# Dry-run recording of buffer lifetimes and the placement of SBUF ring tiles and PSUM banks computed from them

A Trainium2 kernel in Tile, reviewed for correctness before it was run.

## The reference

~~~python
import jax, jax.numpy as jnp
from jax import lax
import numpy as np
D_MODEL = 1024
BATCH = 1
SEQ = 1024
DEPTH = 1
CHUNK = 64
GMLP_BLOCK = 128
GMLP_GROUPS = 4
GMLP_GROUP_WIDTH = 128
GMLP_WIDTH = GMLP_GROUPS * GMLP_GROUP_WIDTH
MLA_HEADS = 8
QK_NOPE_DIM = 64
QK_ROPE_DIM = 32
QK_HEAD_DIM = QK_NOPE_DIM + QK_ROPE_DIM
V_HEAD_DIM = 64
Q_LORA_RANK = 256
KV_LORA_RANK = 128
MLA_WIDTH = MLA_HEADS * V_HEAD_DIM
MIX_WIDTH = GMLP_WIDTH + MLA_WIDTH
ROPE_THETA = 10000.0
Q_BLOCK = 128
IN_PROJ_OFFSETS = (512, 1024, 1280, 1408)
IN_PROJ_WIDTH = 1440
FFN_HIDDEN = 2816
RMS_EPS = 1e-6
kernel_name = "hybrid_gmlp_mla_macaron_block"
def rmsnorm(x, g):
    xf = x.astype(jnp.float32)
    y = xf * lax.rsqrt(jnp.mean(xf * xf, axis=-1, keepdims=True) + RMS_EPS)
    return (y * g.astype(jnp.float32)).astype(x.dtype)
def swiglu(h, w_gate, w_up, w_down):
    return (jax.nn.silu(h @ w_gate) * (h @ w_up)) @ w_down
def rope_tables(positions):
    inv_freq = ROPE_THETA ** (-jnp.arange(0, QK_ROPE_DIM, 2, dtype=jnp.float32) / QK_ROPE_DIM)
    ang = positions.astype(jnp.float32)[..., None] * inv_freq
    return jnp.cos(ang)[:, :, None, :], jnp.sin(ang)[:, :, None, :]
def apply_rope(x, cos, sin):
    xf = x.astype(jnp.float32)
    half = QK_ROPE_DIM // 2
    x1, x2 = xf[..., :half], xf[..., half:]
    return jnp.concatenate([x1 * cos - x2 * sin, x2 * cos + x1 * sin], axis=-1).astype(x.dtype)
def gmlp_mixer(u, v, v_norm, w_s, b_s):
    B, S, _ = u.shape
    nb = S // GMLP_BLOCK
    u = jax.nn.gelu(u)
    v = rmsnorm(jax.nn.gelu(v).reshape(B, S, GMLP_GROUPS, GMLP_GROUP_WIDTH), v_norm)
    v = v.reshape(B, nb, GMLP_BLOCK, GMLP_GROUPS, GMLP_GROUP_WIDTH)
    pos = jnp.arange(GMLP_BLOCK)
    mask = (pos[None, :] // CHUNK) <= (pos[:, None] // CHUNK)
    w = jnp.where(mask[None], w_s, jnp.zeros_like(w_s))
    mixed = jnp.einsum('gij,bnjgc->bnigc', w, v) + b_s.T[None, None, :, :, None]
    return u * mixed.reshape(B, S, GMLP_WIDTH)
def block_causal_attention(q, k, v):
    B, S, H, Dq = q.shape
    nqb = S // Q_BLOCK
    q_blocks = (q * (Dq ** -0.5)).reshape(B, nqb, Q_BLOCK, H, Dq).transpose(1, 0, 2, 3, 4)
    k_chunk = jnp.arange(S) // CHUNK
    def one_block(args):
        qb, idx = args
        q_chunk = (idx * Q_BLOCK + jnp.arange(Q_BLOCK)) // CHUNK
        mask = k_chunk[None, :] <= q_chunk[:, None]
        s = jnp.einsum('bqhd,bkhd->bhqk', qb, k).astype(jnp.float32)
        s = jnp.where(mask[None, None], s, -1e30)
        p = jax.nn.softmax(s, axis=-1).astype(v.dtype)
        return jnp.einsum('bhqk,bkhd->bqhd', p, v)
    out = lax.map(one_block, (q_blocks, jnp.arange(nqb)))
    return out.transpose(1, 0, 2, 3, 4).reshape(B, S, H, v.shape[-1])
def mla_mixer(c_q, c_kv, k_rope, cos, sin, q_latent_norm, w_uq, kv_latent_norm, w_ukv,
              q_head_norm, k_head_norm):
    B, S, _ = c_q.shape
    q = (rmsnorm(c_q, q_latent_norm) @ w_uq).reshape(B, S, MLA_HEADS, QK_HEAD_DIM)
    kv = (rmsnorm(c_kv, kv_latent_norm) @ w_ukv).reshape(B, S, MLA_HEADS, QK_NOPE_DIM + V_HEAD_DIM)
    k_nope, v = kv[..., :QK_NOPE_DIM], kv[..., QK_NOPE_DIM:]
    k_r = jnp.broadcast_to(k_rope[:, :, None, :], (B, S, MLA_HEADS, QK_ROPE_DIM))
    k = jnp.concatenate([k_nope, k_r], axis=-1)
    q = rmsnorm(q, q_head_norm)
    k = rmsnorm(k, k_head_norm)
    q = jnp.concatenate([q[..., :QK_NOPE_DIM], apply_rope(q[..., QK_NOPE_DIM:], cos, sin)], axis=-1)
    k = jnp.concatenate([k[..., :QK_NOPE_DIM], apply_rope(k[..., QK_NOPE_DIM:], cos, sin)], axis=-1)
    out = block_causal_attention(q, k, v)
    return out.reshape(B, S, MLA_WIDTH)
def setup_inputs(seed: int = 0) -> dict:
    key = jax.random.key(seed)
    ks = jax.random.split(key, 32)
    f32 = jnp.float32
    def w(k, shape, fan_in):
        return jax.random.normal(k, shape, f32) * (fan_in ** -0.5)
    def gain(k, shape):
        return 1.0 + 0.01 * jax.random.normal(k, shape, f32)
    L = DEPTH
    x = jax.random.normal(ks[0], (BATCH, SEQ, D_MODEL), f32)
    offsets = jax.random.randint(ks[1], (BATCH, 1), 0, 64, dtype=jnp.int32) * CHUNK
    positions = (offsets + jnp.arange(SEQ, dtype=jnp.int32)[None, :]).astype(jnp.int32)
    return {
        "x": x,
        "positions": positions,
        "ffn1_norm": gain(ks[2], (L, D_MODEL)),
        "ffn1_w_gate": w(ks[3], (L, D_MODEL, FFN_HIDDEN), D_MODEL),
        "ffn1_w_up": w(ks[4], (L, D_MODEL, FFN_HIDDEN), D_MODEL),
        "ffn1_w_down": w(ks[5], (L, FFN_HIDDEN, D_MODEL), FFN_HIDDEN),
        "mix_norm": gain(ks[6], (L, D_MODEL)),
        "w_in": w(ks[7], (L, D_MODEL, IN_PROJ_WIDTH), D_MODEL),
        "gmlp_v_norm": gain(ks[8], (L, GMLP_GROUPS, GMLP_GROUP_WIDTH)),
        "gmlp_w_s": w(ks[9], (L, GMLP_GROUPS, GMLP_BLOCK, GMLP_BLOCK), GMLP_BLOCK),
        "gmlp_b_s": gain(ks[10], (L, GMLP_GROUPS, GMLP_BLOCK)),
        "q_latent_norm": gain(ks[11], (L, Q_LORA_RANK)),
        "w_uq": w(ks[12], (L, Q_LORA_RANK, MLA_HEADS * QK_HEAD_DIM), Q_LORA_RANK),
        "kv_latent_norm": gain(ks[13], (L, KV_LORA_RANK)),
        "w_ukv": w(ks[14], (L, KV_LORA_RANK, MLA_HEADS * (QK_NOPE_DIM + V_HEAD_DIM)), KV_LORA_RANK),
        "q_head_norm": gain(ks[15], (L, QK_HEAD_DIM)),
        "k_head_norm": gain(ks[16], (L, QK_HEAD_DIM)),
        "gmlp_out_norm": gain(ks[17], (L, GMLP_WIDTH)),
        "mla_out_norm": gain(ks[18], (L, MLA_WIDTH)),
        "w_out": w(ks[19], (L, MIX_WIDTH, D_MODEL), MIX_WIDTH),
        "ffn2_norm": gain(ks[20], (L, D_MODEL)),
        "ffn2_w_gate": w(ks[21], (L, D_MODEL, FFN_HIDDEN), D_MODEL),
        "ffn2_w_up": w(ks[22], (L, D_MODEL, FFN_HIDDEN), D_MODEL),
        "ffn2_w_down": w(ks[23], (L, FFN_HIDDEN, D_MODEL), FFN_HIDDEN),
        "final_norm": gain(ks[24], (L, D_MODEL)),
    }
def reference(x, positions, ffn1_norm, ffn1_w_gate, ffn1_w_up, ffn1_w_down, mix_norm, w_in,
              gmlp_v_norm, gmlp_w_s, gmlp_b_s, q_latent_norm, w_uq, kv_latent_norm, w_ukv,
              q_head_norm, k_head_norm, gmlp_out_norm, mla_out_norm, w_out,
              ffn2_norm, ffn2_w_gate, ffn2_w_up, ffn2_w_down, final_norm):
    cos, sin = rope_tables(positions)
    o1, o2, o3, o4 = IN_PROJ_OFFSETS
    for l in range(DEPTH):
        x = x + 0.5 * swiglu(rmsnorm(x, ffn1_norm[l]), ffn1_w_gate[l], ffn1_w_up[l], ffn1_w_down[l])
        h = rmsnorm(x, mix_norm[l]) @ w_in[l]
        u, v = h[..., :o1], h[..., o1:o2]
        c_q, c_kv, k_rope = h[..., o2:o3], h[..., o3:o4], h[..., o4:]
        y_a = gmlp_mixer(u, v, gmlp_v_norm[l], gmlp_w_s[l], gmlp_b_s[l])
        y_b = mla_mixer(c_q, c_kv, k_rope, cos, sin, q_latent_norm[l], w_uq[l],
                        kv_latent_norm[l], w_ukv[l], q_head_norm[l], k_head_norm[l])
        y = jnp.concatenate([rmsnorm(y_a, gmlp_out_norm[l]), rmsnorm(y_b, mla_out_norm[l])], axis=-1)
        x = x + y @ w_out[l]
        x = x + 0.5 * swiglu(rmsnorm(x, ffn2_norm[l]), ffn2_w_gate[l], ffn2_w_up[l], ffn2_w_down[l])
        x = rmsnorm(x, final_norm[l])
    return x
_first_inputs = setup_inputs
def setup_inputs(seed=0):
    import zlib
    import numpy as np
    out = dict(_first_inputs(seed))
    spreads = {}
    factors = {'ffn1_norm': 8.0,
     'mix_norm': 5.593,
     'gmlp_v_norm': 64.0,
     'gmlp_b_s': 64.0,
     'q_latent_norm': 8.0,
     'kv_latent_norm': 19.948,
     'q_head_norm': 8.0,
     'k_head_norm': 8.0,
     'gmlp_out_norm': 64.0,
     'mla_out_norm': 64.0,
     'ffn2_norm': 48.358,
     'final_norm': 32.431}
    for name, (base, spread) in spreads.items():
        noise = np.random.default_rng([zlib.crc32(name.encode()), seed]).standard_normal(out[name].shape)
        drawn = base * np.exp(spread * noise) if base else spread * noise
        out[name] = __import__('jax').numpy.asarray(drawn.astype(out[name].dtype))
    for name, factor in factors.items():
        out[name] = (out[name] * factor).astype(out[name].dtype)
    return out
_narrow_inputs = setup_inputs
def setup_inputs(seed=0):
    out = dict(_narrow_inputs(seed))
    wider = {'gmlp_v_norm': 10.75,
     'gmlp_b_s': 8.99,
     'gmlp_out_norm': 7.16,
     'mla_out_norm': 7.13,
     'ffn2_norm': 4.7,
     'final_norm': 6.43}
    for name, times in wider.items():
        mean = out[name].mean()
        out[name] = (mean + times * (out[name] - mean)).astype(out[name].dtype)
    return out
_drawn_inputs = setup_inputs
def setup_inputs(seed=0):
    import zlib
    import numpy as np
    out = dict(_drawn_inputs(seed))
    spreads = {}
    factors = {}
    for name, (base, spread) in spreads.items():
        noise = np.random.default_rng([zlib.crc32(name.encode()), seed]).standard_normal(out[name].shape)
        drawn = base * np.exp(spread * noise) if base else spread * noise
        out[name] = __import__('jax').numpy.asarray(drawn.astype(out[name].dtype))
    for name, factor in factors.items():
        out[name] = (out[name] * factor).astype(out[name].dtype)
    return out
~~~

## The kernel before

This version deadlocked:

~~~text
DeadlockException: Deadlock detected!
Tile wT4l_b1_15974 (needed by I-15976, InstTensorTensor from kernel.py::448) is waiting for a slot of tag 'ring_69_4403' of pool 'sb' (bufs=1); live tiles on the bytes of that tag's free slots: gf_15635, wB21_b5_14866.
Tile ssf5_15937 (needed by I-15940, InstActivation from kernel.py::968) is waiting for a slot of tag 'ring_69_4376' of pool 'sb' (bufs=1); live tiles on the bytes of that tag's free slots: o4_15924.
Tile aA22h_b1_15964 (needed by I-15968, InstTensorCopy from kernel.py::439) is waiting for a slot of tag 'ring_69_4395' of pool 'sb' (bufs=1); live tiles on the bytes of that tag's free slots: o6_15945.
Tile jf61_15950 (needed by I-15951, InstActivation from kernel.py::968) is waiting for a slot of tag 'ring_69_4386' of pool 'sb' (bufs=1); live tiles on the bytes of that tag's free slots: o5_15935.
If tiles on the same bytes must be live at the same time, give one of them other bytes, for example with offset= or a larger ring window.
  line 1005, in kernel: with tile.TileContext(nc, schedule_with_timeline_sim=True) as tc:
~~~

Parts that the change does not touch are left out, as marked.

~~~python
from contextlib import ExitStack
from fractions import Fraction
import numpy as np
import concourse.bass as bass
import concourse.tile as tile
from concourse import mybir
from concourse.masks import make_identity
F32 = mybir.dt.float32
F32R = mybir.dt.float32r
BF16 = mybir.dt.bfloat16
I32 = mybir.dt.int32
AF = mybir.ActivationFunctionType
ALU = mybir.AluOpType
AX = mybir.AxisListType
PSUM = bass.MemoryType.PSUM
DRAM = bass.MemoryType.DRAM
P = 128
D = 1024
KD = D // P
S = 1024
NT = S // P
FH = 2816
NF = FH // P
GW = 512
H = 8
DN, DR, DV = 64, 32, 64
DQ = DN + DR
QL, KL = 256, 128
LAT = QL + KL + DR
LATS = ((0, QL), (QL, QL + KL), (QL + KL, LAT))
EPS = 1e-6
QSCALE = float(np.float32(DQ) ** np.float32(-0.5))
INV_FREQ = [float(f) for f in np.float32(10000.0) ** (-np.arange(0, DR, 2, dtype=np.float32) / np.float32(DR))]
TWO_PI = Fraction("6.28318530717958647692528676655900576839433879875021")
MAGIC = 12582912.0
PI_F = 3.1415925
def pieces(value, bits, count):
    out = []
    for _ in range(count):
        e = 0
        a = abs(value)
        while a >= 2:
            a /= 2
            e += 1
        while a < 1:
            a *= 2
            e -= 1
        unit = Fraction(2) ** (e - bits + 1)
        p = round(value / unit) * unit
        out.append(float(p))
        value -= p
    return out
def f(ap):
    return ap.bitcast(F32)
class View:
    __slots__ = ("buf",)
    def __init__(self, buf):
        self.buf = buf
    def __getitem__(self, index):
        return self
    def _same(self, *args, **kwargs):
        return self
    rearrange = bitcast = unsqueeze = to_broadcast = _same
class Recorder:
    def __init__(self, dry, step):
        self.dry, self.step = dry, step
    def __getattr__(self, name):
        def issue(*args, **kwargs):
            d = self.dry
            d.clock += self.step
            for v in (*args, *kwargs.values()):
                if isinstance(v, View) and v.buf is not None:
                    if v.buf[1] is None:
                        v.buf[1] = d.clock
                    v.buf[2] = d.clock
        return issue
class Dry:
    def __init__(self):
        self.clock, self.bufs = 0.0, {"sb": [], "ps": []}
        self.vector = self.scalar = self.gpsimd = self.sync = Recorder(self, 0.01)
        self.tensor = Recorder(self, 1.0)
    def take(self, space, shape, name, dt=F32):
        b = [int(np.prod(shape[1:])), None, None, name]
        self.bufs[space].append(b)
        return View(b)
    def const(self, shape, name, dt=F32):
        return View(None)
    small = dram = const
    def identity(self, ap):
        pass
GRAIN = 128
REACH = 160.0
def place(bufs, blocks, grain):
    n = len(bufs)
    size = [-(-b[0] // grain) for b in bufs]
    first = np.array([-1.0 if b[1] is None else b[1] for b in bufs])
    last = np.array([-1.0 if b[2] is None else b[2] for b in bufs])
    reach = np.full(n, REACH)
    order = sorted((i for i in range(n) if bufs[i][1] is not None),
                   key=lambda i: (-size[i] * (last[i] - first[i] + 30.0), i))
    for _ in range(60):
        at, left = placed(order, size, first, last, reach, blocks)
        if left is None:
            return at.tolist()
        reach[(first <= last[left]) & (last >= first[left])] *= 0.6
    raise MemoryError(f"no room for {bufs[left]}")
def placed(order, size, first, last, reach, blocks):
    at = np.full(len(size), -1)
    done = np.zeros(len(size), bool)
    for i in order:
        near = np.flatnonzero(done & (first <= last[i] + reach[i]) & (last >= first[i] - reach[i]))
        room = np.full(blocks, reach[i])
        for j in near:
            gap = max(first[i] - last[j], first[j] - last[i])
            s = room[at[j]:at[j] + size[j]]
            np.minimum(s, gap if gap > 0 else -1.0, out=s)
        w = np.lib.stride_tricks.sliding_window_view(room, size[i]).min(axis=1)
        best = w.max()
        if best <= 0:
            return at, i
        at[i] = np.flatnonzero(w == best)[0]
        done[i] = True
    return at, None
class Real:
    def __init__(self, ctx, tc, dry, floats):
        nc = self.nc = tc.nc
        self.vector, self.scalar, self.gpsimd, self.sync, self.tensor = nc.vector, nc.scalar, nc.gpsimd, nc.sync, nc.tensor
        self.at = {"sb": place(dry.bufs["sb"], floats // GRAIN, GRAIN), "ps": place(dry.bufs["ps"], 8, 1)}
        self.sizes = {k: [b[0] for b in v] for k, v in dry.bufs.items()}
        self.made = {"sb": 0, "ps": 0}
        psum = ctx.enter_context(tc.tile_pool(name="psum", bufs=1, space=PSUM))
        self.drams = ctx.enter_context(tc.tile_pool(name="dram", bufs=1, space=DRAM))
        self.consts = ctx.enter_context(tc.tile_pool(name="cp", bufs=1))
        self.smalls = ctx.enter_context(tc.tile_pool(name="sp", bufs=6))
        pool = ctx.enter_context(tc.tile_pool(name="sb", bufs=1))
        self.floats, self.ring, self.end, self.gaps = floats, pool.ring(4 * floats), 0, 0
        self.banks = psum.tile([P, 8 * 512], F32, name="psum")
    def skip(self, floats):
        if floats > 0:
            self.gaps += 1
            self.ring.tile([P, floats], F32, name=f"gap{self.gaps}")
    def take(self, space, shape, name, dt=F32):
        i = self.made[space]
        self.made[space] += 1
        size = int(np.prod(shape[1:]))
        assert self.sizes[space][i] == size
        if space == "ps":
            o = self.at[space][i] * 512
            return self.banks[:, o:o + size * 512]
        o = self.at[space][i] * GRAIN
        if o < self.end:
            self.skip(self.floats - self.end)
            self.end = 0
        self.skip(o - self.end)
        self.end = o + size
        return self.ring.tile(shape, dt, name=name)
    def const(self, shape, name, dt=F32):
        return self.consts.tile(shape, dt, name=name)
    def small(self, shape, name):
        return self.smalls.tile(shape, F32, tag=f"s{shape[1]}", name=name)
    def dram(self, shape, name):
        return self.drams.tile(shape, F32, name=name)
    def identity(self, ap):
        make_identity(self.nc, ap)
FLOATS = 51 * 1024 - 512
def tile_block(tc, *args):
    with ExitStack() as ctx:
        dry = Dry()
        block(dry, *args)
        block(Real(ctx, tc, dry, FLOATS), *args)
def block(nc, x, positions, ffn1_norm, ffn1_w_gate, ffn1_w_up,
          ffn1_w_down, mix_norm, w_in, gmlp_v_norm, gmlp_w_s, gmlp_b_s, q_latent_norm, w_uq,
          kv_latent_norm, w_ukv, q_head_norm, k_head_norm, gmlp_out_norm, mla_out_norm, w_out,
          ffn2_norm, ffn2_w_gate, ffn2_w_up, ffn2_w_down, final_norm, out):
    mm = nc.tensor.matmul
    x = x[0]
    out = out[0]
    def tile_(shape, name, dt=F32):
        return nc.take("sb", shape, name, dt)
    def big(name):
        return nc.take("ps", [P, 2], name)
    def bank(name):
        return nc.take("ps", [P, 1], name)
    def small(name, w=1):
        return nc.small([P, w], name)
    ident = nc.const([P, P], "ident")
    nc.identity(ident)
    fold = nc.const([P, 64], "fold")
    nc.vector.tensor_tensor(fold, ident[:, 0:64], ident[:, 64:128], op=ALU.add)
    mhalf = nc.const([P, 16], "mhalf")
    nc.gpsimd.memset(mhalf, -0.5)
    mrow = nc.const([1, P], "mrow", BF16)
    nc.gpsimd.memset(mrow, 0.0)
    nc.gpsimd.memset(mrow[:, 0:64], 1.0)
    mneg = nc.const([1, 64], "mneg", BF16)
    nc.gpsimd.memset(mneg, -1e30)
    def rsqrt_mean(ss, name, w, count):
        ms = small(f"ms_{name}", w)
        nc.vector.tensor_scalar(ms, ss, 1.0 / count, EPS, op0=ALU.mult, op1=ALU.add)
        r = small(f"r_{name}", w)
        nc.gpsimd.tensor_tensor(r, ms, mhalf[:, 0:w], op=ALU.pow)
        return r
    def rsqrt_table(ms, name, w, r=None):
        r = small(f"r_{name}", w) if r is None else r
        t = small(f"t_{name}", w)
        nc.scalar.activation(r, ms, AF.Sqrt)
        nc.vector.reciprocal(r, r)
        nc.vector.tensor_tensor(t, r, r, op=ALU.mult)
        nc.vector.scalar_tensor_tensor(t, t, -0.5, ms, op0=ALU.mult, op1=ALU.mult)
        nc.vector.scalar_tensor_tensor(r, t, 1.5, r, op0=ALU.add, op1=ALU.mult)
        return r
    def row_rstd(src, junk, name, count):
        ss = small(f"ss_{name}")
        nc.scalar.activation(junk, src, AF.Square, accum_out=ss)
        return rsqrt_mean(ss, name, 1, count)
    def split(src, hi, lo):
        nc.scalar.copy(hi, src)
        nc.vector.tensor_tensor(lo, src, f(hi), op=ALU.subtract)
    def split_scaled(src, scale, hi, lo):
        nc.scalar.activation(hi, src, AF.Copy, scale=scale)
        nc.vector.scalar_tensor_tensor(lo, src, scale, f(hi), op0=ALU.mult, op1=ALU.subtract)
    def transposed(src, name):
        halves = [bank(f"tp{i}_{name}") for i in range(2)]
        for k in range(KD):
            nc.tensor.transpose(halves[k // 4][:, (k % 4) * P:(k % 4 + 1) * P], src[:, k * P:(k + 1) * P], ident)
        return [hf.rearrange("p (k t) -> p k t", k=4) for hf in halves]
    def normed(xt, g, xn, name, out=None):
        r = row_rstd(xt, xn, name, D)
        nc.vector.scalar_tensor_tensor(xn if out is None else out, xt, r, g, op0=ALU.mult, op1=ALU.mult)
    def rows(t):
        return slice(t * P, (t + 1) * P)
    def load(dst, src):
        nc.sync.dma_start(dst, src)
        return dst
    def q_split(src, shape, name):
        hi, lo = tile_(shape, f"{name}_h", F32R), tile_(shape, f"{name}_l", F32R)
        split(src, hi, lo)
        return hi, lo
    steps = []
    class Step:
        def __init__(self, work=None):
            self.pre, self.works, self.floor = [], [work] if work else [], 0
            steps.append(self)
            self.index = len(steps) - 1
        def before(self, lead, fn, floor=0):
            self.pre.append((max(self.index - lead, floor), fn))
            return self
        def do(self, fn):
            self.works.append(fn)
            return self
    def run_steps():
        agenda = {}
        for st in steps:
            for i, fn in st.pre:
                agenda.setdefault(i, []).append(fn)
        for st in steps:
            for fn in agenda.get(st.index, ()):
                fn()
            for fn in st.works:
                fn()
    NU = NF // 2
    HALVES = ((0, 2), (2, 4))
    class XOps:
        def __init__(self, name):
            self.nm, self.b, self.ops = name, {}, {}
        def tile(self, i, xt, g):
            xn = tile_([P, D], f"xn{i}_{self.nm}")
            normed(xt, g, xn, f"{self.nm}{i}")
            hv = transposed(xn, f"{self.nm}{i}")
            n, c = i // 4, (i % 4) * P
            for k in range(2):
                if i % 4 == 0:
                    self.b[k, n] = tile_([P, 4, 512], f"b{k}{n}_{self.nm}")
                nc.scalar.copy(self.b[k, n][:, :, c:c + P], hv[k])
            if i == 3:
                self.split("B11", self.b[0, 0])
                self.split("B21", self.b[1, 0])
        def split(self, key, src, parts=HALVES):
            if key not in self.ops:
                self.ops[key] = [tile_([P, 4, 512], f"x{key}{n}_{self.nm}", F32R) for n in "hl"]
            hi, lo = self.ops[key]
            for a, b in parts:
                nc.scalar.copy(hi[:, a:b], src[:, a:b])
                nc.vector.tensor_tensor(lo[:, a:b], src[:, a:b], f(hi[:, a:b]), op=ALU.subtract)
        def sums(self):
            b11, b12, b21, b22 = self.b[0, 0], self.b[0, 1], self.b[1, 0], self.b[1, 1]
            t3 = tile_([P, 4, 512], f"t3_{self.nm}")
            t2 = tile_([P, 4, 512], f"t2_{self.nm}")
            for a, b in HALVES:
                nc.vector.tensor_tensor(t3[:, a:b], b22[:, a:b], b12[:, a:b], op=ALU.subtract)
                nc.vector.tensor_tensor(t2[:, a:b], t3[:, a:b], b11[:, a:b], op=ALU.add)
                nc.vector.tensor_tensor(b21[:, a:b], b21[:, a:b], t2[:, a:b], op=ALU.subtract)
                self.split("T2", t2, ((a, b),))
            for a, b in HALVES:
                nc.vector.tensor_tensor(b12[:, a:b], b12[:, a:b], b11[:, a:b], op=ALU.subtract)
                self.split("T1", b12, ((a, b),))
            self.split("T3", t3)
            self.split("B22", b22)
            self.split("T4", b21)
    PRODUCTS = (("P1", "A11", "B11", "a"), ("P2", "A12", "B21", "b"), ("P6", "S2", "T2", "a"), ("P5", "S1", "T1", "c"),
                ("P7", "S3", "T3", "a"), ("P3", "S4", "B22", "c"), ("P4", "A22", "T4", "a"))
    BY_NAME = {p[0]: p for p in PRODUCTS}
    FIRST = ("P1", "P2", "P5")
    QUARTERS = {"A11": (0, 0), "A21": (0, 1), "A12": (1, 0), "A22": (1, 1)}
    ORDER_H = ("A11", "A12", "S4", "A22", "S1", "S2", "S3")
    LEAD_LOAD, LEAD_SUM, LEAD_SPLIT = 9, 3, 2
    class GateUp:
# ... lines 308 to 324 left out
        def sums(self, u, which):
            if which == 0:
                self.sum(u, "S1", "A21", "A22", ALU.add)
                self.sum(u, "S2", "S1", "A11", ALU.subtract)
            else:
                self.sum(u, "S4", "A12", "S2", ALU.subtract)
                self.sum(u, "S3", "A11", "A21", ALU.subtract)
# ... lines 332 to 338 left out
        def product(self, u, pn, ka, kb, pair):
# ... lines 340 to 359 left out
            if pn == "P4":
                sg = tile_([P, 512], f"sg_{nm}")
                nc.scalar.activation(sg, bk[:, 0:512], AF.Silu)
                nc.vector.tensor_tensor(h[u, hk], bk[:, 512:D], sg, op=ALU.mult)
            else:
                c = ev[u, {"P2": "P1", "P7": "P5", "P3": "P6"}[pn]]
                nc.vector.tensor_tensor(c, bk, c, op=ALU.add)
# ... lines 367 to 377 left out
        def hsum(self, u, d, x0, x1, op):
            t = self.h[u, d] = tile_([P, 512], f"h{d}_{self.tag}{u}")
            nc.vector.tensor_tensor(t, self.h[u, x0], self.h[u, x1], op=op)
        def steps(self, order, floor=0, loaded=()):
            at = {}
            for u, (pn, ka, kb, pair) in order:
                st = at[u, pn] = Step(lambda u=u, a=(pn, ka, kb, pair): self.product(u, *a))
                if pn == "P1":
                    for k in range(2):
                        if (u, k) not in loaded:
                            st.before(LEAD_LOAD - k, lambda u=u, k=k: self.load(u, k))
                if pn == "P6":
# ... lines 390 to 393 left out
    EARLY = [(0, BY_NAME["P1"]), (0, BY_NAME["P2"]), (1, BY_NAME["P1"]), (1, BY_NAME["P2"])]
    GU_ORDER = EARLY + [(u, p) for u in range(NU) for p in PRODUCTS if (u, p) not in EARLY]
    DOWN = (("P3", "S4", "B22", "B"), ("P1", "A11", "B11", "A"), ("P2", "A12", "B21", "B"), ("P6", "S2", "T2", "A"),
            ("P5", "S1", "T1", "B"), ("P7", "S3", "T3", "A"), ("P4", "A22", "T4", "A"))
    DOWN_FIRST = ("P3", "P1", "P2", "P5")
    CHUNKS = ((0, 2), (2, 2), (4, 2), (6, 2), (8, 2), (10, 1))
    BLOCKS = {"B11": (0, 0), "B12": (0, 1), "B21": (1, 0), "B22": (1, 1)}
    INTO = {"P3": ((0, 1),), "P1": ((0, 0),), "P2": ((0, 0),), "P6": ((0, 1),), "P5": ((0, 1), (1, 1)), "P7": ((1, 1),),
            "P4": ((1, 0),)}
    DONE = {"P5": 0, "P4": 1}
    LEAD_H, LEAD_WD, LEAD_DS = 5, 5, 1
    class Down:
        def __init__(self, tag, hd, wd, res, finish, tail=None):
            self.tag, self.hd, self.res, self.finish, self.tail = tag, hd, res, finish, tail
            self.wdv = wd.rearrange("(u k p) e -> p u k e", k=2, p=P)
# ... lines 409 to 441 left out
        def split_r(self, key, ci):
            v = self.b[key, ci]
            shape = [P, CHUNKS[ci][1], 512]
            hi = tile_(shape, f"w{key}h_{self.tag}{ci}", F32R)
            lo = tile_(shape, f"w{key}l_{self.tag}{ci}", F32R)
            nc.scalar.copy(hi, v)
            nc.vector.tensor_tensor(lo, v, f(hi), op=ALU.subtract)
            self.r[key, ci] = hi, lo
        def product(self, pn, ka, kb, group, ci):
            if pn in DOWN_FIRST and ci == 0:
                self.banks[group] = [bank(f"{group}{i}_{self.tag}{pn}") for i in range(4)]
            banks = self.banks[group]
            last = pn == "P4"
            if last and ci == 4:
                return
            cis = (4, 5) if last and ci == 5 else (ci,)
            work = [(c, j, t) for c in cis for j in range(CHUNKS[c][1]) for t in range(4)]
            if len(cis) > 1:
                work.sort(key=lambda w: w[2])
            for c, j, t in work:
# ... lines 462 to 466 left out
                mm(banks[t], hl[:, j, tl], dh[:, j, :], start=False, stop=c == 5, skip_group_check=True)
                if last and c == 5:
                    self.evacuate(pn, t, banks[t])
            if ci == 5 and not last:
                for t in range(4):
                    self.evacuate(pn, t, banks[t])
        def evacuate(self, pn, t, ps):
# ... lines 474 to 477 left out
            if pn in DONE:
                self.finish(4 * DONE[pn] + t, self.x[4 * DONE[pn] + t])
            elif pn == "P7" and self.tail is not None:
                self.tail(4 + t, self.x[4 + t])
        def steps(self):
# ... lines 483 to 519 left out
    for t in range(4):
        xo1.tile(t, xts[t], g1)
    made = gu1.steps(GU_ORDER, loaded=((0, 0), (0, 1)))
    for i, j in ((4, 0), (5, 0), (6, 1), (7, 1)):
        steps[j].do(lambda i=i: xo1.tile(i, xts[i], g1))
    steps[2].do(xo1.sums)
    def rope_angles():
# ... lines 527 to 534 left out
        nc.sync.dma_start(graw[0:DN, 1:2], k_head_norm[0][0:DN].unsqueeze(1))
        nc.gpsimd.tensor_scalar(gqcol[0:DN], graw[0:DN, 0:1], QSCALE, None, op0=ALU.mult)
        nc.gpsimd.tensor_copy(gkcol[0:DN], graw[0:DN, 1:2])
        if True:
# ... lines 539 to 547 left out
            for mult, bits, count in ((4096, 7, 8), (1, 12, 4)):
                period = TWO_PI * mult
                nc.vector.tensor_scalar(k, a, float(1 / period), MAGIC, op0=ALU.mult, op1=ALU.add)
                nc.vector.tensor_scalar(k, k, MAGIC, None, op0=ALU.subtract)
                for piece in pieces(period, bits, count):
                    nc.vector.scalar_tensor_tensor(a, k, -piece, a, op0=ALU.mult, op1=ALU.add)
            both = tile_([P, 2, NT, 16], "both")
            nc.vector.tensor_scalar(both[:, 1], a, PI_F, -PI_F, op0=ALU.min, op1=ALU.max)
            nc.vector.scalar_tensor_tensor(k, both[:, 1], -1.0, both[:, 1], op0=ALU.mult, op1=ALU.max)
            nc.vector.tensor_scalar(both[:, 0], k, -1.0, float(np.float32(np.pi / 2)), op0=ALU.mult, op1=ALU.add)
            nc.scalar.activation(cossin, both, AF.Sin)
    made[2, "P1"].do(rope_angles)
# ... lines 560 to 644 left out
    def rope_tables():
# ... lines 646 to 653 left out
        def tables(i, cc, sn):
            for j in range(2):
# ... lines 656 to 658 left out
                nc.gpsimd.tensor_tensor(sn[:, :, js], cossin[:, 1], ghd[:, i, 2 + j:3 + j, :].to_broadcast([P, NT, 16]),
                                        op=ALU.mult)
            nc.gpsimd.tensor_scalar(sn[:, :, 0:16], sn[:, :, 0:16], -1.0, None, op0=ALU.mult)
        tables(0, mx["ccq"], mx["snq"])
        tables(1, kt[0], kt[1])
# ... lines 664 to 719 left out
    def latent_tile(t):
# ... lines 721 to 759 left out
        for i in range(2):
            nc.vector.tensor_scalar(rs[:, 8 * i:8 * i + 8], rr[:, 8 * i:8 * i + 8], rl[:, i:i + 1], None, op0=ALU.mult)
        nc.vector.tensor_tensor(q_t, q_t, rs[:, 0:8].unsqueeze(2).to_broadcast([P, H, DQ]), op=ALU.mult)
        nc.vector.tensor_tensor(k_t[:, :, 0:DN], k_t[:, :, 0:DN], rs[:, 8:16].unsqueeze(2).to_broadcast([P, H, DN]),
# ... lines 764 to 773 left out
    for ch in ("u0 u1 m0 g0 u2 u3 m1 g1 u4 u5 m2 g2 u6 u7 m3 g3 a0 c0 a1 k0 l0 c1 a2 l1 c2 a3 k1 l2 c3 a4 l3 c4 a5 k2 l4 "
               "c5 a6 c6 a7 c7 k3 l5 l6 l7").split():
        sm[ch] = Step(lambda f=works[ch[0]], n=int(ch[1]): f(n))
    v0 = vs[0].index
    vs[0].before(12, mix_gain)
# ... lines 779 to 814 left out
    def scores(h, t):
        qh, ql, kh, kl = mx["qk", h]
        n = (t + 1) * P
        tl = slice(t * P, n)
        ps = bank(f"s{h}_{t}") if n <= 512 else big(f"s{h}_{t}")
        for c0 in range(0, n, 512):
            c1 = min(max(n, c0 + 256), c0 + 512)
            cs = slice(c0, c1)
            last = n <= c0 + 512
            mm(ps[:, cs], qh[:, tl], kh[:, cs], start=True, stop=False)
            mm(ps[:, cs], qh[:, tl], kl[:, cs], start=False, stop=False)
            mm(ps[:, cs], ql[:, tl], kh[:, cs], start=False, stop=not last)
        mm(ps[:, n - 64:n], mrow, mneg, start=False, stop=True)
        nm = small(f"nm{h}_{t}")
# ... lines 829 to 877 left out
    ORDER = "PSTWF"
    TP = 2,3
# ... lines 880 to 902 left out
    wo = {}
    last = len(items) - 1
    def load_out(k):
        hi = tile_([P, D], f"woh{k}", F32R)
# ... lines 907 to 913 left out
    for k in range(KD):
        att[last - 3 + k // 2].before(0, lambda k=k: load_out(k))
    def out_gain_b():
        mx["goB"] = load(tile_([P, GW], "goB"), mla_out_norm[0].partition_broadcast(P))
    att[last].do(out_gain_b)
    def y_tile(t):
        y = tile_([P, D], f"y{t}")
# ... lines 921 to 931 left out
    def out_tile(t):
# ... lines 933 to 949 left out
        xo2.tile(t, x2, mx["g2"])
    att[last + 1].do(lambda: y_tile(0))
    att[last + 2].do(lambda: y_tile(1))
    ws_ = {t: Step(lambda t=t: out_tile(t)) for t in range(NT)}
    for t in range(2, NT):
# ... lines 955 to 973 left out
    def finish2(t, x3):
# ... lines 975 to 981 left out
        r = rsqrt_mean(tot, f"fin{t}", 1, D)
        nc.vector.tensor_scalar(o[:, 0:512], o[:, 0:512], r, None, op0=ALU.mult)
        nc.sync.dma_start(out[rows(t), 0:512], o[:, 0:512])
        nc.scalar.activation(o[:, 512:D], o[:, 512:D], AF.Copy, scale=r)
# ... lines 986 to 988 left out
_INS = ["x", "positions", "ffn1_norm", "ffn1_w_gate", "ffn1_w_up", "ffn1_w_down", "mix_norm", "w_in",
# ... lines 990 to 992 left out
_OUTS = [((1, S, D), "float32")]
def kernel(**inputs):
# ... lines 995 to 998 left out
    for name in _INS:
        a = np.ascontiguousarray(inputs[name])
        arrays[f"in_{name}"] = a
        args.append(nc.dram_tensor(f"in_{name}", a.shape, mybir.dt.from_np(a.dtype), kind="ExternalInput").ap())
    for i, (shape, dtype) in enumerate(_OUTS):
        args.append(nc.dram_tensor(f"out_{i}", shape, mybir.dt.from_np(np.dtype(dtype)), kind="ExternalOutput").ap())
# ... lines 1005 to 1009 left out
~~~

## The change

The kernel runs its program twice. A dry pass records when each buffer is in use, `place` packs the buffers into 404 SBUF grains and 8 PSUM banks, and the real pass reproduces those offsets in one SBUF ring by emitting gap tiles. The change starts a lifetime at the `take` call instead of at the first recorded use, so a buffer owns its bytes from the moment the ring hands them out. Every taken buffer now gets a place, including one that no instruction touches.

~~~diff
--- before.py
+++ after.py
@@ -69,19 +69,17 @@
             d = self.dry
             d.clock += self.step
             for v in (*args, *kwargs.values()):
                 if isinstance(v, View) and v.buf is not None:
-                    if v.buf[1] is None:
-                        v.buf[1] = d.clock
                     v.buf[2] = d.clock
         return issue
 class Dry:
     def __init__(self):
         self.clock, self.bufs = 0.0, {"sb": [], "ps": []}
         self.vector = self.scalar = self.gpsimd = self.sync = Recorder(self, 0.01)
         self.tensor = Recorder(self, 1.0)
     def take(self, space, shape, name, dt=F32):
-        b = [int(np.prod(shape[1:])), None, None, name]
+        b = [int(np.prod(shape[1:])), self.clock, self.clock, name]
         self.bufs[space].append(b)
         return View(b)
     def const(self, shape, name, dt=F32):
         return View(None)
@@ -92,13 +90,12 @@
 REACH = 160.0
 def place(bufs, blocks, grain):
     n = len(bufs)
     size = [-(-b[0] // grain) for b in bufs]
-    first = np.array([-1.0 if b[1] is None else b[1] for b in bufs])
-    last = np.array([-1.0 if b[2] is None else b[2] for b in bufs])
+    first = np.array([b[1] for b in bufs])
+    last = np.array([b[2] for b in bufs])
     reach = np.full(n, REACH)
-    order = sorted((i for i in range(n) if bufs[i][1] is not None),
-                   key=lambda i: (-size[i] * (last[i] - first[i] + 30.0), i))
+    order = sorted(range(n), key=lambda i: (-size[i] * (last[i] - first[i] + 30.0), i))
     for _ in range(60):
         at, left = placed(order, size, first, last, reach, blocks)
         if left is None:
             return at.tolist()
~~~

## The check

The check is the build for the chip, then a run in the instruction-level simulator with its race detector on. The run must end, and the outputs must be finite and agree with the reference within bounds. The ways it can end:

A. it passes
B. a data race: two accesses to the same memory (SBUF, PSUM or DRAM) that nothing orders, a PSUM bank conflict among them
C. a semaphore race: a wait that different increments can meet, or an increment or clear that is not ordered with a wait and can change what the wait sees
D. deadlock or hang: instructions wait on each other for ever, whether the build finds the cycle, the simulator stops, or the run times out
E. NaN or inf turns up in an output or on the way
F. wrong values: finite, but they differ from the reference by more than the check allows
G. a read of memory that was never written or still holds another tile's data, or an access out of bounds
H. the build refuses the kernel: no space, an operand or instruction that the hardware rules do not allow, or a check of the builder such as low-precision accumulation
I. the chip stops the program with an error

## The review, before the run

**Effect of the change.** `b = [..., self.clock, self.clock, name]` makes `first` the clock at the take. The old `first` was the clock of the first use, normally 0.01 or 1.0 later. Most visible tiles are taken just before their first use, so their intervals barely grow. `order` now covers all buffers, so no `at` stays at -1.

**The old deadlock against the old lifetimes.** Each reported pair should already have had disjoint bytes if lifetimes alone decided the placement.
- `ssf5` is blocked by `o4`. `finish2` runs for row tile 4 and then 5. `ssf5` is born in the P7 tail and should be summed in `finish2(5)`, while `o4` is used until the store in `finish2(4)`. They overlap by first use too.
- `wT4l_b1` is blocked by `gf`. The final gain should be needed until `finish2(7)`, after all of P4, and `wT4l_b1` is a P4 operand. They overlap.
- `wB21_b5` is still live with P7 evacuated, so a P4 access to chunk 5 is still pending. That comes after chunk 1.

`placed` rejects any overlap: `gap if gap > 0 else -1.0`, then `best <= 0`. The planned bytes were therefore disjoint and the real bytes were not. The plan and the ring had drifted apart.

**Where they can drift.** There are two candidates in `Real.take`.
1. A buffer never used in the dry pass had `at = -1`. Then `o = -128` and `self.end = size - 128`, while the ring cursor stands at `size`. The change repairs this. However, the names around the failure (`o`, `ssf`, `jf`, `aA22`, `wT4`) are all used, and an unused buffer earlier would have scrambled the ring long before FFN2's P7.
2. `self.end = o + size` assumes that the ring advances by exactly `4 * size` bytes. SBUF tiles are padded, apparently to 32 bytes per partition. The visible large tiles are multiples of 8 floats. `ssf{t}` is an `accum_out` target whose shape is hidden; two half-row sums would be 2 floats, or 8 bytes. Padding then adds 24 bytes, and the gap after it (504 bytes modulo 512) adds 8 more, so the cursor is 8 floats ahead. At the next wrap, `self.skip(self.floats - self.end)` no longer fits. If the ring then restarts the gap at byte 0, every later tile lands at an unrelated offset.

The second candidate fits the symptom. P7 completed, `o4` was placed and live, and the tiles after about `ssf4` collide with long-lived tiles. `Real.take` and the tail are untouched. With `x4`–`x7`, `o4`–`o7`, `gf`, A22 and T4 holding roughly 40% of the ring, some P4 split or tail tile should again land on a tile whose release needs P4.

**Space.** Lifetimes only grow. A take at the same clock as another buffer's last use now gives gap 0 and counts as a conflict. This could hurt PSUM, where eight banks are tight in attention and in `Down` (groups A and B, four each). In the visible `Down` order, P1 lies between P3's evacuation and P2's take. Attention's order is partly hidden. Failure would raise `MemoryError`.

**Checked and found safe.**
- Dry and real passes take buffers in the same order, and `assert self.sizes[space][i] == size` holds them to it.
- `View` methods return the same buffer, so slices, bitcasts and keyword operands are all recorded.
- 51712 floats are exactly 404 grains of 128.
- PSUM is one tile, so reuse of a bank is ordered by tracked accesses and no slot wait arises there. `big` takes two adjacent banks, and score matmuls write at most 512 columns, within the bank limit given on the Trainium skill's "PSUM — Partial Sum Buffer" page.
- No arithmetic changes, so numerics and accumulation flags are as before.
- Ring tiles get their slot at first write and release after all accessors, so a wrong offset shows as a wait, not as corruption.

**Least trusted place.** `self.end = o + size` followed by exact `skip` arithmetic, for a tile that is not a whole number of padding units.

Chances: A 21%, B 1%, C 1%, D 66%, E 1%, F 2%, G 1%, H 7%, I 0%.

Forecast: D.

## The result

The version deadlocked.

~~~text
DeadlockException: Deadlock detected!
Tile ssf4_15918 (needed by I-15922, InstActivation from kernel.py::965) is waiting for a slot of tag 'ring_69_4360' of pool 'sb' (bufs=1); live tiles on the bytes of that tag's free slots: jf41_15921.
Tile wT4h_b3_16044 (needed by I-16047, InstTensorCopy from kernel.py::444) is waiting for a slot of tag 'ring_69_4416' of pool 'sb' (bufs=1); live tiles on the bytes of that tag's free slots: ssf5_15929.
Tile o7_15949 (needed by I-15956, InstTensorTensor from kernel.py::966) is waiting for a slot of tag 'ring_69_4382' of pool 'sb' (bufs=1); live tiles on the bytes of that tag's free slots: ssf7_15951.
Tile aA22l_b5_16114 (needed by I-16116, InstTensorTensor from kernel.py::437) is waiting for a slot of tag 'ring_69_4432' of pool 'sb' (bufs=1); live tiles on the bytes of that tag's free slots: o5_15927.
If tiles on the same bytes must be live at the same time, give one of them other bytes, for example with offset= or a larger ring window.
  line 1002, in kernel: with tile.TileContext(nc, schedule_with_timeline_sim=True) as tc:
~~~

## The repair

A later version passed the same check. Against the failing version:

~~~diff
--- before.py
+++ after.py
@@ -143,19 +143,19 @@
         assert self.sizes[space][i] == size
         if space == "ps":
             o = self.at[space][i] * 512
             return self.banks[:, o:o + size * 512]
         o = self.at[space][i] * GRAIN
         if o < self.end:
             self.skip(self.floats - self.end)
             self.end = 0
         self.skip(o - self.end)
-        self.end = o + size
+        self.end = o + -(-size // 8) * 8
         return self.ring.tile(shape, dt, name=name)
     def const(self, shape, name, dt=F32):
         return self.consts.tile(shape, dt, name=name)
     def small(self, shape, name):
         return self.smalls.tile(shape, F32, tag=f"s{shape[1]}", name=name)
     def dram(self, shape, name):
         return self.drams.tile(shape, F32, name=name)
     def identity(self, ap):
         make_identity(self.nc, ap)
~~~

## Why

**The fault.** `Real.take` keeps its own account of where the ring cursor stands: `self.end = o + size`. The gap before the next tile is computed from it, by `self.skip(o - self.end)` or, at a wrap, `self.skip(self.floats - self.end)`. The account holds only if the ring advances by exactly `size` floats. The ring pads each tile to 32 bytes per partition, which is 8 floats.

For a size that is a multiple of 8 nothing is lost. Take s floats with s mod 8 = r, r not 0. The tile advances the ring by s + (8 − r). The next planned offset is a multiple of 128, so the gap is 128m − s and is padded by r more. Together they advance 128m + 8, and the account says 128m.

Each such tile puts the ring 8 floats ahead of the plan. A shifted tile that fills its grains reaches into the next grain. At the end of the ring the closing gap no longer fits. Tiles that `place` kept apart can then share bytes.

**The message.** In the earlier message, both `ssf5` and `jf61` are needed by the Activation at line 968. The change removes three net lines, so that is line 965 here.
- `ssf4_15918` is created before `jf41_15921`, and I-15922 follows at once. That Activation very likely writes both. `jf41` has the bytes and `ssf4` waits for them, so one instruction holds what it lacks.
- `o7_15949` is created before `ssf7_15951` but first written at line 966, after line 965 writes `ssf7`. `o7` waits for `ssf7`. `ssf7` should be released only in `finish2(7)`, which also works on the `o` tile.
- `ssf5_15929` comes before `wT4h_b3_16044`. The T4 tile waits for `ssf5`. T4 is an operand of P4, and `DONE` calls `finish2(5)` only after P4's bank is complete, chunk 3 included.
- `o5_15927` comes before `aA22l_b5_16114`. The A22 tile waits for `o5`, which `finish2(5)` scales and stores. P4 needs A22's chunk 5 before that.

The release of `ssf` inside `finish2` is inferred, because those lines are left out.

**Why the change did not help.** It moves the start of each planned lifetime to the take. The plan already had to separate overlapping lifetimes, because `placed` turns an overlap into −1.0 and rejects it. The error arises when the plan is replayed, and the change does not touch that.

**The repair.** `self.end = o + -(-size // 8) * 8` rounds the account up to the ring's padding. The account then equals the cursor. Both kinds of gap become multiples of 8, since 128 and 51712 are. It is the only line changed and the version passed, so it removes the cause and gives the tiles the bytes that were planned. It has an effect only if some taken size is not a multiple of 8, so at least one such tile exists.

The lifetime edits stay in the passing version. Whether they are needed is open: the rounding on top of the older lifetimes was not run. `order` now also covers a buffer that is never used, whose place would otherwise be −1. No run shows that such a buffer exists.

**Not settled.** The shape of `ssf`, whether it is the first tile whose size is not a multiple of 8, what the ring does with a gap that does not fit, and hence the real offset of each tile. The numbers 15919 and 15920 lie between `ssf4` and `jf41`. If both are gap tiles, a wrap lies between them, because only a wrap calls `skip` twice.

## On a chip

Nothing reaches a chip: the exception is raised while the kernel is built, in the `TileContext` at line 1002. It is no mere objection of a checker, since the tiles' real bytes overlap and their releases need each other. This rests on the tool message, the code and, for the releases inside `finish2`, the inference above.

## The review in hindsight

The review forecast D and named the line that was repaired. The deciding step was to ask whether the old deadlock's pairs overlapped already under the old lifetimes. For the pairs it examined they did, as far as the printed lines show, so "The planned bytes were therefore disjoint and the real bytes were not", and longer lifetimes alone were no cure for that. It then found `self.end = o + size` and did the sum: 24 bytes of padding on a 2-float tile, 8 on its gap, 8 floats of drift. The repair rounds the account up to a multiple of 8 floats, the padding unit of that sum.

Two points stayed assumptions and were marked so: the width of `ssf{t}` and the restart of an unfitting gap at byte 0. The result confirms neither. The review expected a P4 split or tail tile to collide, and both kinds appear in the message. It did not foresee the shortest cycle, in which, very likely, a single Activation's two outputs share bytes, though the two entries for line 968 in the earlier message showed that this line needs both `ssf` and `jf`.

## What to carry to other kernels

When code replays a computed layout through an allocator, check that its own cursor advances by the allocator's padded size, for the smallest and oddest tile as well as for the large ones. When a change adjusts a planner after a slot deadlock, first test the reported pairs against the old plan. If the plan already kept them apart, look at how the plan is carried out: a better plan does not mend that, and here the kernel deadlocked again on other tiles.
